# A change to a kernel

A Trainium2 kernel in Tile. Each change is traced through the code before it is run; then its result is given, and at the end why.

## The inputs

From the reference program:

~~~python
D_MODEL = 1024
BATCH = 1
SEQ = 1024
DEPTH = 1
GRID_W = 64
D_MIX = D_MODEL
ATTN_WIDTH = D_MIX // 2
REC_WIDTH = D_MIX - ATTN_WIDTH
HEAD_DIM = 128
N_Q_HEADS = ATTN_WIDTH // HEAD_DIM
N_KV_HEADS = 2
KV_GROUPS = N_Q_HEADS // N_KV_HEADS
ROPE_THETA = 10000.0
ROPE_AXIS_DIM = HEAD_DIM // 2
Q_BLOCK = 128
REC_HEAD_DIM = 128
N_REC_HEADS = REC_WIDTH // REC_HEAD_DIM
REC_CHUNK = 64
D_FF = 2816
EPS = 1e-6
IN_SPLITS = (N_Q_HEADS * HEAD_DIM,
             N_KV_HEADS * HEAD_DIM,
             N_KV_HEADS * HEAD_DIM,
             REC_WIDTH,
             REC_WIDTH,
             REC_WIDTH,
             REC_WIDTH,
             REC_WIDTH)
D_IN_MIX = 512 + 256 + 256 + 5 * 512
kernel_name = "hybrid_gqa_hgrn2_macaron_encoder"
_drawn_inputs = setup_inputs
def setup_inputs(seed: int = 0) -> dict:
    key = jax.random.key(seed)
    ks = jax.random.split(key, 16)
    nrm = lambda k, shape, s: jax.random.normal(k, shape, jnp.float32) * s
    gain = lambda k, shape: 1.0 + 0.02 * jax.random.normal(k, shape, jnp.float32)
    return {
        "x": nrm(ks[0], (BATCH, SEQ, D_MODEL), 1.0),
        "ffn1_norm": gain(ks[1], (DEPTH, D_MODEL)),
        "ffn1_w_in": nrm(ks[2], (DEPTH, D_MODEL, 2 * D_FF), D_MODEL ** -0.5),
        "ffn1_w_out": nrm(ks[3], (DEPTH, D_FF, D_MODEL), D_FF ** -0.5),
        "mix_norm": gain(ks[4], (DEPTH, D_MODEL)),
        "w_in_mix": nrm(ks[5], (DEPTH, D_MODEL, D_IN_MIX), D_MODEL ** -0.5),
        "attn_q_norm": gain(ks[6], (DEPTH, HEAD_DIM)),
        "attn_k_norm": gain(ks[7], (DEPTH, HEAD_DIM)),
        "attn_out_norm": gain(ks[8], (DEPTH, ATTN_WIDTH)),
        "rec_lb_logits": nrm(ks[9], (2, DEPTH + 1, REC_WIDTH), 0.5),
        "rec_out_norm": gain(ks[10], (DEPTH, REC_HEAD_DIM)),
        "w_out_mix": nrm(ks[11], (DEPTH, D_MIX, D_MODEL), D_MIX ** -0.5),
        "ffn2_norm": gain(ks[12], (DEPTH, D_MODEL)),
        "ffn2_w_in": nrm(ks[13], (DEPTH, D_MODEL, 2 * D_FF), D_MODEL ** -0.5),
        "ffn2_w_out": nrm(ks[14], (DEPTH, D_FF, D_MODEL), D_FF ** -0.5),
        "final_norm": gain(ks[15], (DEPTH, D_MODEL)),
    }
def setup_inputs(seed=0):
    import zlib
    import numpy as np
    out = dict(_drawn_inputs(seed))
    spreads = {}
    factors = {'ffn1_norm': 4.564,
     'attn_q_norm': 5.253,
     'attn_k_norm': 5.18,
     'attn_out_norm': 5.48,
     'rec_out_norm': 7.65,
     'ffn2_norm': 8.0,
     'final_norm': 2.865}
    for name, (base, spread) in spreads.items():
        noise = np.random.default_rng([zlib.crc32(name.encode()), seed]).standard_normal(out[name].shape)
        drawn = base * np.exp(spread * noise) if base else spread * noise
        out[name] = __import__('jax').numpy.asarray(drawn.astype(out[name].dtype))
    for name, factor in factors.items():
        out[name] = (out[name] * factor).astype(out[name].dtype)
    return out
~~~

## The kernel

This version passes the check below.

~~~python
from contextlib import ExitStack
from itertools import count
import numpy as np
import concourse.bacc as _bacc
import concourse.bass as bass
import concourse.tile as tile
from concourse import mybir
from concourse.bass_utils import run_bass_kernel_spmd as _run
from concourse.masks import make_identity
F32 = mybir.dt.float32
F32R = mybir.dt.float32r
I32 = mybir.dt.int32
U8 = mybir.dt.uint8
AF = mybir.ActivationFunctionType
ALU = mybir.AluOpType
AX = mybir.AxisListType
PSUM = bass.MemoryType.PSUM
P = 128
T = 1024
D = 1024
NT = T // P
NK = D // P
DFF = 2816
NF = DFF // P
HD = 128
NQ = 4
NKV = 2
NREC = 4
NCH = T // P
EPS = 1e-6
RS_SCALE = 2.0 ** -28
RS_MAGIC = 0x5F3759DF - (1 << 23) - (1 << 31)
WHOLE = (slice(0, D),)
HALVES = (slice(0, D // 2), slice(D // 2, D))
LEVELS = (1, 2, 4, 8, 16, 32, 64)
C_AQ, C_AK, C_AV = 0, 512, 768
C_RQ, C_RF, C_RB, C_RI, C_RG = 1024, 1536, 2048, 2560, 3072
class Trunk:
    def __init__(self, ctx, tc, io):
        self.tc, self.nc, self.io = tc, tc.nc, io
        nc = self.nc
        pool = lambda name, **kw: ctx.enter_context(tc.tile_pool(name=name, **kw))
        self.const = pool("const", bufs=1)
        self.gpool = pool("gains", bufs=1)
        self.hpool = pool("h", bufs=4)
        self.wpool = pool("w", bufs=3)
        self.stat = pool("stat", bufs=4)
        self.dpool = pool("scratch", bufs=1, space=bass.MemoryType.DRAM)
        self.ident = self.const.tile([P, P], F32, name="ident")
        make_identity(nc, self.ident)
        self.banks = {}
    def open_psum(self, ctx, prefix, **spec):
        for tag, (bufs, width) in spec.items():
            pool = ctx.enter_context(
                self.tc.tile_pool(name=f"{prefix}_{tag}", bufs=bufs, space=PSUM, reuse_waits="tile")
            )
            self.banks[tag] = (pool, width)
    def ps(self, name, tag="pp"):
        pool, width = self.banks[tag]
        return pool.tile([P, width], F32, name=name, tag=tag)
    def rstd(self, ss, n, width, tag):
        nc = self.nc
        work = self.stat.tile([P, 9, n], F32, name=f"rs_{tag}", tag=f"rs{n}")
        parts = iter(work[:, i, :] for i in range(9))
        v, t, w = next(parts), next(parts).bitcast(I32), next(parts)
        nc.vector.tensor_scalar(v, ss, RS_SCALE / width, RS_SCALE * EPS, ALU.mult, ALU.add)
        nc.vector.tensor_single_scalar(t, v.bitcast(I32), 1, op=ALU.logical_shift_right)
        nc.vector.tensor_scalar(w.bitcast(I32), t, -1, RS_MAGIC, ALU.mult, ALU.add)
        for c in (0.75, 3.0 * 2.0 ** -4, 3.0 * 2.0 ** -10):
            q, y = next(parts), next(parts)
            if n == 1:
                nc.vector.scalar_tensor_tensor(
                    out=q, in0=w, scalar=v, in1=w, op0=ALU.mult, op1=ALU.mult
                )
            else:
                nc.vector.tensor_mul(q, w, w)
                nc.vector.tensor_mul(q, q, v)
            nc.vector.scalar_tensor_tensor(
                out=y, in0=q, scalar=-c, in1=w, op0=ALU.add, op1=ALU.mult
            )
            w = y
        return w
    def split(self, hl, src, lo_engine=None):
        nc = self.nc
        nc.scalar.copy(hl[:, 0, :], src)
        (lo_engine or nc.vector).tensor_sub(hl[:, 1, :], src, hl[:, 0, :].bitcast(F32))
    def gain_row(self, name):
        g = self.gpool.tile([P, D], F32, name=f"g_{name}", tag="gain")
        self.nc.sync.dma_start(g, self.io[name].partition_broadcast(P))
        return g
    def new_h(self, name):
        return [
            [self.hpool.tile([P, NK, 512], F32R, name=f"{name}_{half}_{j}", tag="h") for j in range(2)]
            for half in range(2)
        ]
    def row_rstd(self, x, junk, name, parts=WHOLE):
        n = len(parts)
        ss = self.stat.tile([P, n], F32, name=f"ss_{name}", tag=f"ss{n}")
        for i, cols in enumerate(parts):
            self.nc.scalar.activation(
                junk[:, cols], x[:, cols], AF.Square, accum_out=ss[:, i : i + 1]
            )
        if n == 2:
            self.nc.vector.tensor_add(ss[:, 0:1], ss[:, 0:1], ss[:, 1:2])
        return self.rstd(ss[:, 0:1], 1, D, name)
    def norm_rows(self, x, gain, xn, name, parts=WHOLE, junk=None):
        r = self.row_rstd(x, xn if junk is None else junk, name, parts)
        for cols in parts:
            self.nc.vector.scalar_tensor_tensor(
                out=xn[:, cols], in0=x[:, cols], scalar=r, in1=gain[:, cols],
                op0=ALU.mult, op1=ALU.mult,
            )
    def rows_to_h(self, xn, h, t, name, tag="ph"):
        nc = self.nc
        width = self.banks[tag][1]
        half, c = divmod(t, 4)
        sl = slice(c * P, (c + 1) * P)
        for j in range(D // width):
            pt = self.ps(f"pt_{name}_{t}_{j}", tag)
            n = width // P
            for k in range(n):
                i = (j * n + k) * P
                nc.tensor.transpose(pt[:, k * P : (k + 1) * P], xn[:, i : i + P], self.ident)
            ptv = pt.rearrange("p (k t) -> p k t", t=P)
            hi, lo = (h[half][i][:, j * n : (j + 1) * n, sl] for i in range(2))
            nc.scalar.copy(hi, ptv)
            nc.vector.tensor_sub(lo, ptv, hi.bitcast(F32))
    def load_split(self, src, shape, name, pool=None, tag="whl", lo_engine=None):
        raw = self.wpool.tile([P, 1024], F32, name=f"raw_{name}", tag="raw")
        self.nc.sync.dma_start(raw.rearrange("p (a b) -> p a b", b=shape[1]), src)
        hl = (pool or self.wpool).tile([P, 2, 1024], F32R, name=f"hl_{name}", tag=tag)
        self.split(hl, raw, lo_engine)
        return hl
    def proj_T(self, out, hl, h, half, cols=slice(0, 512)):
        nc = self.nc
        for k in range(NK):
            ks = slice(k * P, (k + 1) * P)
            for i, (a, b) in enumerate(((0, 0), (0, 1), (1, 0))):
                nc.tensor.matmul(
                    out, hl[:, a, ks], h[half][b][:, k, cols],
                    start=(k == 0 and i == 0), stop=(k == NK - 1 and i == 2),
                )
    def ffn(self, name, x, h, pools, done, start=None, mid=None):
        nc, io = self.nc, self.io
        w_in = io[f"{name}_w_in"].rearrange("(k p) c -> p k c", p=P)
        w_out = io[f"{name}_w_out"]
        blocks = [[0, 1], [2, 3]] + [list(range(i, i + 3)) for i in range(4, NF, 3)]
        act, wo = {}, {}
        def up_load(f, where=None, **kw):
            return [
                self.load_split(
                    w_in[:, :, j * DFF + f * P : j * DFF + (f + 1) * P], (NK, P), f"{name}_in_{f}_{j}",
                    where() if where else None, **kw,
                )
                for j in range(2)
            ]
        turn = count()
        def out_pool():
            return pools[f"wo{next(turn) % 3}"]
        def early_pool():
            n = next(turn)
            return pools["wo2" if n == 2 else "w1"]
        def up_half(f, hl, half):
            pg = self.ps(f"{name}_pg_{f}_{half}")
            self.proj_T(pg[:, 0:512], hl[0], h, half)
            self.proj_T(pg[:, 512:1024], hl[1], h, half)
            gated(f, half, pg)
        def gated(f, half, pg):
            if half == 0:
                act[f] = pools["act"].tile([P, 2, T], F32R, name=f"{name}_act_{f}", tag="act")
            sg = pools["tmp"].tile([P, 512], F32, name=f"{name}_sg_{f}_{half}", tag="sg")
            nc.scalar.activation(sg, pg[:, 0:512], AF.Silu)
            nc.vector.tensor_mul(sg, sg, pg[:, 512:1024])
            self.split(act[f][:, :, half * 512 : (half + 1) * 512], sg, nc.gpsimd)
        def up_tile(f):
            hl = up_load(f)
            for half in range(2):
                up_half(f, hl, half)
        def load_out(f):
            src = w_out[f * P : (f + 1) * P, :].rearrange("p (a b) -> p a b", b=1024)
            wo[f] = self.load_split(src, (1, 1024), f"{name}_out_{f}", out_pool())
        def down(block, last):
            for t in range(NT):
                ts = slice(t * P, (t + 1) * P)
                py = self.ps(f"{name}_py_{block[0]}_{t}")
                for d in range(2):
                    ds = slice(d * 512, (d + 1) * 512)
                    for f in block:
                        for i, (a, b) in enumerate(((0, 0), (0, 1), (1, 0))):
                            nc.tensor.matmul(
                                py[:, ds], act[f][:, a, ts], wo[f][:, b, ds],
                                start=(f == block[0] and i == 0), stop=(f == block[-1] and i == 2),
                            )
                for cols in HALVES if last else WHOLE:
                    nc.vector.scalar_tensor_tensor(
                        out=x[t][:, cols], in0=py[:, cols], scalar=0.5, in1=x[t][:, cols],
                        op0=ALU.mult, op1=ALU.add,
                    )
                if last:
                    done(t)
            if last:
                done(NT)
        first, pg = {}, {}
        for half in range(2):
            for quarter in range(2):
                if start:
                    with self.tc.high_priority():
                        start(2 * half + quarter)
                for f in blocks[0]:
                    if half == 0 and quarter == 0:
                        where = out_pool if f == 0 else early_pool if "w1" in pools else None
                        first[f] = up_load(f, where, lo_engine=nc.gpsimd if start else None)
                    if quarter == 0:
                        pg[f] = self.ps(f"{name}_pg_{f}_{half}")
                    for j in range(2):
                        lo = j * 512 + quarter * 256
                        self.proj_T(
                            pg[f][:, lo : lo + 256], first[f][j], h, half,
                            slice(quarter * 256, (quarter + 1) * 256),
                        )
                    if quarter == 1:
                        gated(f, half, pg[f])
        for n, b in enumerate(blocks):
            for f in b:
                load_out(f)
            nxt = blocks[n + 1] if n + 1 < len(blocks) else []
            if nxt:
                up_tile(nxt[0])
            down(b, not nxt)
            for f in nxt[1:]:
                up_tile(f)
            if n == 1 and mid:
                mid()
    def vectors(self, tmp):
        nc, io = self.nc, self.io
        n_lb = 2 * 2 * NREC
        rows = tmp.tile([n_lb + NQ, P], F32, name="rows", tag="xn")
        nc.sync.dma_start(rows[:n_lb, :], io["rec_lb_logits"].rearrange("s j (h p) -> (s j h) p", p=P))
        nc.sync.dma_start(rows[n_lb:, :], io["attn_out_norm"].rearrange("(h p) -> h p", p=P))
        pt = self.ps("rows_T", "ph")
        n = n_lb + NQ
        nc.tensor.transpose(pt[:, :n], rows, self.ident[:n, :n])
        cols = self.const.tile([P, n], F32, name="cols")
        nc.vector.tensor_copy(cols, pt[:, :n])
        self.attn_gain = cols[:, n_lb:n]
        lg = cols[:, :n_lb].rearrange("p (s j h) -> p s j h", j=2, h=NREC)
        mx = self.const.tile([P, 2, 1, NREC], F32, name="lb_max")
        nc.vector.tensor_max(mx, lg[:, :, 0:1, :], lg[:, :, 1:2, :])
        e = self.const.tile([P, 2, 2, NREC], F32, name="lb_exp")
        for j in range(2):
            nc.vector.tensor_sub(e[:, :, j : j + 1, :], lg[:, :, j : j + 1, :], mx)
        nc.scalar.activation(e, e, AF.Exp)
        den = self.const.tile([P, 2, 1, NREC], F32, name="lb_den")
        nc.vector.tensor_add(den, e[:, :, 0:1, :], e[:, :, 1:2, :])
        nc.vector.reciprocal(den, den)
        self.lb = self.const.tile([P, 2, 1, NREC], F32, name="lb")
        nc.vector.tensor_mul(self.lb, e[:, :, 0:1, :], den)
        self.one_lb = self.const.tile([P, 2, 1, NREC], F32, name="one_lb")
        nc.vector.tensor_scalar(self.one_lb, self.lb, -1.0, 1.0, ALU.mult, ALU.add)
        self.masks = self.const.tile([P, len(LEVELS), P], U8, name="masks")
        mf = tmp.tile([P, len(LEVELS), P], F32, name="masks_f", tag="xn")
        nc.sync.dma_start(mf, io["level_masks"].rearrange("l s t -> s l t"))
        nc.vector.tensor_copy(self.masks, mf)
        self.ones = self.const.tile([P, 1], F32, name="ones")
        nc.vector.memset(self.ones, 1.0)
        self.small = {}
        for key in ("attn_q_norm", "attn_k_norm", "rec_out_norm"):
            g = self.const.tile([P, HD], F32, name=f"g_{key}")
            nc.sync.dma_start(g, io[key].partition_broadcast(P))
            self.small[key] = g
        gq = self.small["attn_q_norm"]
        nc.vector.tensor_scalar_mul(gq, gq, HD ** -0.5)
    def scratch(self, name, shape):
        return self.dpool.tile(list(shape), F32, name=f"d_{name}", tag=f"d_{name}")
    def natural(self, h, c0, name, evac):
        nc = self.nc
        w = self.io["w_in_mix"].rearrange("(k p) c -> p k c", p=P)
        hl = [
            self.load_split(w[:, 4 * j : 4 * j + 4, c0 : c0 + 256], (4, 256), f"{name}_w{j}")
            for j in range(2)
        ]
        for half in range(2):
            ps = self.ps(f"{name}_ps{half}").rearrange("p (t c) -> p t c", c=256)
            for tt in range(4):
                ts = slice(tt * P, (tt + 1) * P)
                for k in range(NK):
                    ws = slice((k % 4) * 256, (k % 4 + 1) * 256)
                    for i, (a, b) in enumerate(((0, 0), (0, 1), (1, 0))):
                        nc.tensor.matmul(
                            ps[:, tt, :], h[half][a][:, k, ts], hl[k // 4][:, b, ws],
                            start=(k == 0 and i == 0), stop=(k == NK - 1 and i == 2),
                        )
            evac(half, ps)
    def rec_proj(self, h, n, pools):
        nc = self.nc
        w = self.io["w_in_mix"].rearrange("(k p) c -> p k c", p=P)
        q = pools["q"].tile([P, T], F32, name=f"rq_{n}", tag="q")
        f = pools["f"].tile([P, 2, T], F32, name=f"rf_{n}", tag="f")
        for j, c in enumerate((C_RF, C_RB, C_RQ)):
            c += n * P
            hl = self.load_split(w[:, :, c : c + P], (NK, P), f"rec_w_{n}_{j}")
            ps = self.ps(f"rec_ps_{n}_{j}")
            for half in range(2):
                self.proj_T(ps[:, half * 512 : (half + 1) * 512], hl, h, half)
            if j == 2:
                nc.scalar.copy(q, ps)
            else:
                nc.scalar.activation(f[:, j, :], ps, AF.Sigmoid)
                nc.vector.tensor_scalar(
                    f[:, j, :], f[:, j, :], self.one_lb[:, j, :, n], self.lb[:, j, :, n],
                    ALU.mult, ALU.add,
                )
        return q, f
    def hgrn(self, n, q, f, v, pools, out):
        nc = self.nc
        ff, fb = (f[:, j, :].rearrange("p (b two) -> p b two", two=2) for j in range(2))
        qv = q.rearrange("p (b two) -> p b two", two=2)
        x = pools["x"].tile([P, 3, 2, T], F32, name=f"hx_{n}", tag="x")
        pair = lambda buf, kq: x[:, buf, kq, :].rearrange("p (b two) -> p b two", two=2)
        for fd, buf_even in ((ff, 0), (fb, 1)):
            for par in range(2):
                buf = buf_even if par == 0 else 1 - buf_even
                nc.scalar.activation(
                    pair(buf, 0)[:, :, par], fd[:, :, par], AF.Copy, bias=1.0, scale=-1.0
                )
                nc.vector.tensor_mul(
                    pair(1 - buf, 1)[:, :, par], fd[:, :, par], qv[:, :, par]
                )
        kd = pools["t4"].tile([P, T], F32, name=f"kd_{n}", tag="t4")
        nc.gpsimd.tensor_add(kd, x[:, 0, 0, :], x[:, 1, 0, :])
        pd = self.ps(f"diag_{n}", "ph")
        for c in range(NCH):
            cs = slice(c * P, (c + 1) * P)
            nc.tensor.matmul(pd[:, cs], kd[:, cs], q[:, cs], start=True, stop=True)
        a = pools["A"].tile([P, T], F32, name=f"A_{n}", tag="A")
        nc.scalar.copy(a, pd)
        av = a.rearrange("p (c t) -> p c t", t=P)
        tot, cur = f, 0
        rest = x[:, 1]
        for lv, hw in enumerate(LEVELS):
            now, nxt = x[:, cur], x[:, 2 - cur]
            pl = self.ps(f"lv_{n}_{hw}", "ph")
            for c in range(NCH):
                cs = slice(c * P, (c + 1) * P)
                nc.tensor.matmul(pl[:, cs], now[:, 0, cs], now[:, 1, cs], start=True, stop=True)
            last = hw == LEVELS[-1]
            nq = 2 if last else 4
            nb = T // (nq * hw)
            view = lambda z: z.rearrange("p k (b q h) -> p k b q h", q=nq, h=hw)
            nowv, nxtv, restv = view(now), view(nxt), view(rest)
            swap = slice(1, 2) if last else slice(1, 3)
            grp = lambda z: z[:, :, :, swap, :].rearrange("p k b q h -> p k b (q h)")
            nc.scalar.copy(grp(nxtv), grp(restv))
            tv = tot.rearrange("p d (b q) -> p d b q", q=nq)
            for qd in ((0, 1) if last else (0, 3, 1, 2)):
                dst = (nxtv if qd in (0, 3) else restv)[:, :, :, qd, :]
                src = nowv[:, :, :, qd, :]
                sib = tv[:, :, :, qd ^ 1 : (qd ^ 1) + 1]
                d0 = qd & 1
                if d0 and lv == 0:
                    for k in range(2):
                        nc.vector.tensor_mul(
                            dst[:, k], src[:, k], sib[:, 1 - k].broadcast_to([P, nb, hw])
                        )
                else:
                    nc.vector.tensor_mul(
                        dst, src, sib[:, d0 : d0 + 2].broadcast_to([P, 2, nb, hw])
                    )
            plv = pl.rearrange("p (c t) -> p c t", t=P)
            if last:
                for lo, hi in ((slice(0, hw), slice(hw, P)), (slice(hw, P), slice(0, hw))):
                    nc.scalar.copy(av[lo, :, hi], plv[lo, :, hi])
            else:
                nc.vector.copy_predicated(
                    av, self.masks[:, lv : lv + 1, :].broadcast_to([P, NCH, P]), plv
                )
            nt = T // (2 * hw)
            new = pools["tot"].tile([P, 3, nt], F32, name=f"tot_{n}_{hw}", tag=f"tot{lv % 2}")
            t2 = tot.rearrange("p d (b two) -> p d b two", two=2)
            if lv == 0:
                nc.vector.tensor_mul(new[:, 0:2, :], t2[:, :, :, 0], t2[:, :, :, 1])
                nc.scalar.copy(new[:, 2, :], new[:, 0, :])
            else:
                nc.vector.tensor_mul(new, t2[:, :, :, 0], t2[:, :, :, 1])
            tot, cur = new, 2 - cur
        fk_bq, bk_fq, dead = x[:, cur], rest, x[:, 2 - cur]
        kt = []
        for j, src in enumerate((fk_bq, bk_fq)):
            pt = self.ps(f"ktp_{n}_{j}", "ph")
            for c in range(NCH):
                cs = slice(c * P, (c + 1) * P)
                nc.tensor.transpose(pt[:, cs], src[:, 0, cs], self.ident)
            t = pools["t4"].tile([P, T], F32, name=f"kt_{n}_{j}", tag="t4")
            nc.scalar.copy(t, pt)
            kt.append(t)
        vs = v[:, :, n * HD : (n + 1) * HD]
        for j, order in enumerate((range(NCH - 1), range(NCH - 1, 0, -1))):
            pu = self.ps(f"U_{n}_{j}", "ph")
            prev = None
            for c in order:
                cs = slice(c * P, (c + 1) * P)
                nc.tensor.matmul(pu[:, cs], kt[j][:, cs], vs[:, c, :], start=True, stop=True)
            for c in order:
                cs = slice(c * P, (c + 1) * P)
                to = c + 1 if j == 0 else c - 1
                dst = dead[:, j, to * P : (to + 1) * P]
                if prev is None:
                    nc.vector.tensor_copy(dst, pu[:, cs])
                else:
                    nc.vector.scalar_tensor_tensor(
                        out=dst, in0=prev, scalar=tot[:, j, c : c + 1], in1=pu[:, cs],
                        op0=ALU.mult, op1=ALU.add,
                    )
                prev = dst
        po = self.ps(f"o_{n}", "ph")
        for c in range(NCH):
            cs = slice(c * P, (c + 1) * P)
            terms = [(a[:, cs], vs[:, c, :])]
            if c > 0:
                terms.append((bk_fq[:, 1, cs], dead[:, 0, cs]))
            if c < NCH - 1:
                terms.append((fk_bq[:, 1, cs], dead[:, 1, cs]))
            for i, (l, r) in enumerate(terms):
                nc.tensor.matmul(po[:, cs], l, r, start=(i == 0), stop=(i == len(terms) - 1))
        o = pools["t4"].tile([P, T], F32, name=f"on_{n}", tag="t4")
        self.head_norm(o, po, NCH, self.small["rec_out_norm"], f"rec{n}")
        nc.sync.dma_start(
            out.rearrange("(c p) e -> p c e", p=P), o.rearrange("p (c e) -> p c e", e=HD)
        )
    def head_norm(self, o, ps, n, gain, name):
        nc = self.nc
        nc.scalar.activation(o, ps, AF.Square)
        ov = o.rearrange("p (c e) -> p c e", e=HD)
        ss = self.stat.tile([P, n], F32, name=f"ss_{name}", tag="ss8")
        nc.vector.tensor_reduce(ss, ov, AX.X, ALU.add)
        r = self.rstd(ss, n, HD, name)
        nc.vector.tensor_mul(
            ov, ps.rearrange("p (c e) -> p c e", e=HD), r.unsqueeze(2).broadcast_to([P, n, HD])
        )
        nc.gpsimd.tensor_mul(ov, ov, gain.unsqueeze(1).broadcast_to([P, n, HD]))
    def mixer_in(self, h, pools, d):
        nc = self.nc
        v = pools["v"].tile([P, NCH, 512], F32, name="v_rec", tag="v")
        for c in range(2):
            nc_ = slice(c * 256, (c + 1) * 256)
            self.natural(
                h, C_RI + c * 256, f"ri{c}",
                lambda half, ps: nc.scalar.copy(v[:, half * 4 : half * 4 + 4, nc_], ps),
            )
        def roped(dst, gain, c0, name):
            def evac(half, ps):
                x, xs = (
                    pools["st"].tile([P, T], F32, name=f"{name}{half}_{i}", tag="st") for i in range(2)
                )
                rope = pools["rope"].tile([P, 2, 4, HD], F32, name=f"rope_{name}{half}", tag="rope")
                for j in range(2):
                    nc.sync.dma_start(
                        rope[:, j],
                        self.io["rope"][j][half * 512 : (half + 1) * 512, :].rearrange(
                            "(t p) e -> p t e", p=P
                        ),
                    )
                self.head_norm(x, ps.rearrange("p t c -> p (t c)"), 8, gain, f"{name}{half}")
                xv = x.rearrange("p (a two e) -> p a two e", two=2, e=32)
                sv = xs.rearrange("p (a two e) -> p a two e", two=2, e=32)
                for i in range(2):
                    nc.scalar.copy(sv[:, :, i, :], xv[:, :, 1 - i, :])
                shape = [P, 4, 2, HD]
                cos, sin = (rope[:, j].unsqueeze(2).broadcast_to(shape) for j in range(2))
                x4 = x.rearrange("p (t n e) -> p t n e", n=2, e=HD)
                s4 = xs.rearrange("p (t n e) -> p t n e", n=2, e=HD)
                nc.vector.tensor_mul(x4, x4, cos)
                nc.gpsimd.tensor_mul(s4, s4, sin)
                nc.vector.tensor_add(x, x, xs)
                for i in range(2):
                    tp = half * 2 + i
                    nc.sync.dma_start(
                        dst[tp][:, c0 : c0 + 256].rearrange("(t p) c -> p t c", p=P),
                        x[:, i * 512 : (i + 1) * 512].rearrange("p (t c) -> p t c", c=256),
                    )
            return evac
        def plain(dst, c0, func, name):
            def evac(half, ps):
                x = pools["st"].tile([P, 4, 256], F32, name=f"{name}{half}", tag="st")
                nc.scalar.activation(x, ps, func)
                nc.sync.dma_start(
                    dst[half][:, c0 : c0 + 256].rearrange("(t p) c -> p t c", p=P), x
                )
            return evac
        def aq(c):
            self.natural(h, C_AQ + c * 256, f"aq{c}",
                         roped(d["q"], self.small["attn_q_norm"], c * 256, f"aq{c}"))
        def ak():
            self.natural(h, C_AK, "ak", roped(d["k"], self.small["attn_k_norm"], 0, "ak"))
        def av():
            self.natural(h, C_AV, "av", plain(d["v"], 0, AF.Copy, "av"))
        def rg(c):
            self.natural(h, C_RG + c * 256, f"rg{c}", plain(d["g"], c * 256, AF.Silu, f"rg{c}"))
        fill = [[], [lambda: aq(0)], [lambda: aq(1)], [ak], [av, lambda: rg(0), lambda: rg(1)]]
        qf = self.rec_proj(h, 0, pools)
        for n in range(NREC):
            with self.tc.high_priority():
                self.hgrn(n, *qf, v, pools, d["rec"][n])
            if n + 1 < NREC:
                qf = self.rec_proj(h, n + 1, pools)
            for f in fill[n + 1]:
                f()
    def attention(self, d, pools, gain2, h2):
        nc, io = self.nc, self.io
        s4 = lambda name, tag: pools[tag].tile([P, 1024], F32, name=name, tag=tag)
        w_out = io["w_out_mix"]
        def out_units(r0, name, lo_engine):
            units = []
            for j in range(4):
                r = r0 + j * P
                src = w_out[r : r + P, :].rearrange("p (a b) -> p a b", b=1024)
                where = (pools["wo"], "wo") if j == 3 else (None, "whl")
                units.append(self.load_split(src, (1, 1024), f"{name}{j}", *where, lo_engine=lo_engine))
            return units
        kT = self.hpool.tile([P, 2, NKV, T], F32R, name="kT", tag="h")
        vt = self.hpool.tile([P, 2, 2, 1024], F32R, name="v_attn", tag="h")
        def k_tile(kv):
            raw = s4(f"kraw{kv}", "xn" if kv else "p")
            for tp in range(4):
                nc.sync.dma_start(
                    raw[:, tp * 256 : (tp + 1) * 256].rearrange("p (t e) -> p t e", e=HD),
                    d["k"][tp][:, kv * HD : (kv + 1) * HD].rearrange("(t p) e -> p t e", p=P),
                )
            pt = self.ps(f"kTp{kv}")
            for t in range(NT):
                nc.tensor.transpose(pt[:, t * P : (t + 1) * P], raw[:, t * P : (t + 1) * P], self.ident)
            self.split(kT[:, :, kv, :], pt)
        def v_tiles():
            for j in range(2):
                raw = s4(f"vraw{j}", "p")
                nc.sync.dma_start(
                    raw.rearrange("p (t c) -> p t c", c=256),
                    d["v"][j].rearrange("(t p) c -> p t c", p=P),
                )
                self.split(vt[:, j], raw)
        def q_tile(tp):
            raw = s4(f"qraw{tp}", "p")
            nc.sync.dma_start(
                raw.rearrange("p (t c) -> p t c", c=512), d["q"][tp].rearrange("(t p) c -> p t c", p=P)
            )
            pt = self.ps(f"qTp{tp}")
            for n in range(NQ):
                for tt in range(2):
                    o, i = n * 256 + tt * P, tt * 512 + n * P
                    nc.tensor.transpose(pt[:, o : o + P], raw[:, i : i + P], self.ident)
            qT = pools["qT"].tile([P, 2, 1024], F32R, name=f"qT{tp}", tag="qT")
            self.split(qT, pt)
            return qT
        def softmax(tp, n, tt, qT):
            kv = n // (NQ // NKV)
            nm = f"{tp}_{n}_{tt}"
            qs = slice(n * 256 + tt * P, n * 256 + (tt + 1) * P)
            ps = self.ps(f"s{nm}")
            for j in range(2):
                if j:
                    yield
                ks = slice(j * 512, (j + 1) * 512)
                for i, (a, b) in enumerate(((0, 0), (0, 1), (1, 0))):
                    nc.tensor.matmul(
                        ps[:, ks], qT[:, a, qs], kT[:, b, kv, ks], start=(i == 0), stop=(i == 2)
                    )
            neg_max = self.stat.tile([P, 1], F32, name=f"nmax{nm}", tag="nmax")
            nc.vector.tensor_reduce(neg_max, ps, AX.X, ALU.max, negate=True)
            p = s4(f"p{nm}", "p")
            den = self.stat.tile([P, 1], F32, name=f"den{nm}", tag="den")
            nc.scalar.activation(p, ps, AF.Exp, bias=neg_max, accum_out=den)
            rd = self.stat.tile([P, 1], F32, name=f"rd{nm}", tag="rd")
            nc.vector.reciprocal(rd, den)
            nc.gpsimd.tensor_scalar_mul(p[:, 0:512], p[:, 0:512], rd)
            nc.scalar.mul(p[:, 512:], p[:, 512:], rd)
            yield p
        def transposed(p, out, tp, n, tt, j):
            pt = self.ps(f"ptp{tp}_{n}_{tt}_{j}", "b")
            for t in range(4):
                i = (j * 4 + t) * P
                nc.tensor.transpose(pt[:, t * P : (t + 1) * P], p[:, i : i + P], self.ident)
            src = pt.rearrange("p (s t) -> p s t", t=P)
            hi, lo = (out[j][:, i, :, tt * P : (tt + 1) * P] for i in range(2))
            nc.scalar.copy(hi, src)
            nc.vector.tensor_sub(lo, src, hi.bitcast(F32))
        def values(tp, n, pT, oT, sq):
            kv = n // (NQ // NKV)
            ps = self.ps(f"pv{tp}_{n}", "b")[:, 0:256]
            for st in range(NT):
                j, i4 = divmod(st, 4)
                vs = slice(i4 * 256 + kv * HD, i4 * 256 + (kv + 1) * HD)
                for i, (a, b) in enumerate(((0, 0), (0, 1), (1, 0))):
                    nc.tensor.matmul(
                        ps, vt[:, j, a, vs], pT[j][:, b, i4, :],
                        start=(st == 0 and i == 0), stop=(st == NT - 1 and i == 2),
                    )
            g = self.attn_gain[:, n : n + 1]
            hi = oT[:, 0, n, :]
            nc.scalar.mul(hi, ps, g)
            nc.vector.scalar_tensor_tensor(
                out=oT[:, 1, n, :], in0=ps, scalar=g, in1=hi.bitcast(F32),
                op0=ALU.mult, op1=ALU.subtract,
            )
            if n == 0:
                nc.scalar.activation(sq, ps, AF.Square)
            else:
                s1 = pools["sq"].tile([P, 256], F32, name=f"sq{tp}_{n}", tag="sq")
                nc.scalar.activation(s1, ps, AF.Square)
                nc.gpsimd.tensor_add(sq, sq, s1)
        def project(lhs, units, name, evac):
            for dd in range(2):
                ds = slice(dd * 512, (dd + 1) * 512)
                py = self.ps(f"{name}_{dd}", "o")
                for n in range(4):
                    for i, (a, b) in enumerate(((0, 0), (0, 1), (1, 0))):
                        nc.tensor.matmul(
                            py, lhs(a, n), units[n][:, b, ds],
                            start=(n == 0 and i == 0), stop=(n == 3 and i == 2),
                        )
                evac(ds, py)
        def rec_out(t, units):
            sl = slice(t * P, (t + 1) * P)
            rg = s4(f"rg{t}", "rg")
            for n in range(NREC):
                nc.sync.dma_start(rg[:, n * HD : (n + 1) * HD], d["rec"][n][sl, :])
            hs = slice((t % 4) * P, (t % 4 + 1) * P)
            nc.sync.dma_start(rg[:, 512:], d["g"][t // 4][hs, :])
            x1 = s4(f"x1_{t}", "x1")
            nc.sync.dma_start(x1, d["x1"][t])
            nc.gpsimd.tensor_mul(rg[:, 0:512], rg[:, 0:512], rg[:, 512:])
            pt = self.ps(f"rT{t}", "o")
            for n in range(NREC):
                ns = slice(n * P, (n + 1) * P)
                nc.tensor.transpose(pt[:, ns], rg[:, ns], self.ident)
            rT = pools["rT"].tile([P, 2, 512], F32R, name=f"recT{t}", tag="rT")
            self.split(rT, pt)
            project(
                lambda a, n: rT[:, a, n * P : (n + 1) * P], units, f"py{t}",
                lambda ds, py: nc.vector.tensor_add(x1[:, ds], py, x1[:, ds]),
            )
            nc.sync.dma_start(d["x2"][t], x1)
        def attn_scale(tp, sq):
            pss = self.ps(f"oss{tp}", "o")
            for tt in range(2):
                nc.tensor.matmul(
                    pss[:, tt : tt + 1], sq[:, tt * P : (tt + 1) * P], self.ones, start=True, stop=True
                )
            return self.rstd(pss[:, 0:2], 2, NQ * HD, f"ao{tp}")
        def attn_out(tp, tt, oT, r, units):
            t = tp * 2 + tt
            x = s4(f"x2_{t}", "xs")
            nc.sync.dma_start(x, d["x2"][t])
            project(
                lambda a, n: oT[:, a, n, tt * P : (tt + 1) * P], units, f"pa{t}",
                lambda ds, py: nc.vector.scalar_tensor_tensor(
                    out=x[:, ds], in0=py, scalar=r[:, tt : tt + 1], in1=x[:, ds],
                    op0=ALU.mult, op1=ALU.add,
                ),
            )
            nc.sync.dma_start(d["x3"][t], x)
            return x
        def to_ffn(t, x, xn=None):
            if xn is None:
                xn = pools["xn"].tile([P, D], F32, name=f"xn_n2_{t}", tag="xn")
            self.norm_rows(x, gain2, xn, f"n2_{t}")
            return lambda: self.rows_to_h(xn, h2, t, "n2", "o")
        rec_units = out_units(NQ * HD, "wor", nc.vector)
        seq = [(tp, n, tt) for tp in range(4) for n in range(NQ) for tt in range(2)]
        qT, oT, sq, p, pT, scale = {}, {}, {}, {}, {}, {}
        units, late = None, []
        def stage_a(i):
            tp, n, tt = seq[i]
            if (n, tt) == (0, 0):
                oT[tp] = pools["oT"].tile([P, 2, NQ, 256], F32R, name=f"oT{tp}", tag="oT")
                sq[tp] = pools["sq"].tile([P, 256], F32, name=f"ssq{tp}", tag="ssq")
            return softmax(tp, n, tt, qT[tp])
        def finish_a(i, steps):
            for p[i] in steps:
                pass
        with self.tc.high_priority():
            k_tile(0)
            qT[0] = q_tile(0)
            finish_a(0, stage_a(0))
            v_tiles()
            finish_a(1, stage_a(1))
            k_tile(1)
        for i, (tp, n, tt) in enumerate(seq):
            if i + 2 < len(seq):
                if seq[i + 2][1:] == (0, 0):
                    qT[tp + 1] = q_tile(tp + 1)
                ahead = stage_a(i + 2)
                next(ahead)
            if tt == 0:
                pT[i] = [
                    pools["pt"].tile([P, 2, 4, 256], F32R, name=f"pT{tp}_{n}_{j}", tag="pt")
                    for j in range(2)
                ]
            pair = i - tt
            transposed(p[i], pT[pair], tp, n, tt, 0)
            if i + 2 < len(seq):
                finish_a(i + 2, ahead)
            transposed(p[i], pT[pair], tp, n, tt, 1)
            if tt == 1:
                values(tp, n, pT[pair], oT[tp], sq[tp])
            if i < NT:
                rec_out(i, rec_units)
            if i == NT:
                units = out_units(0, "woa", nc.vector)
            if tp > 0 and (n, tt) in ((1, 0), (1, 1)):
                if tt == 0:
                    scale[tp - 1] = attn_scale(tp - 1, sq[tp - 1])
                x = attn_out(tp - 1, tt, oT[tp - 1], scale[tp - 1], units)
                t = 2 * tp - 2 + tt
                if tp < 3:
                    to_ffn(t, x)()
                else:
                    late.append(x)
        scale[3] = attn_scale(3, sq[3])
        xn = pools["oT"].tile([P, 2, D], F32, name="xn_late", tag="oT")
        for t in (4, 6):
            if t == 6:
                late = [attn_out(3, tt, oT[3], scale[3], units) for tt in range(2)]
            for f in [to_ffn(t + tt, late[tt], xn[:, tt]) for tt in range(2)]:
                f()
def open_pools(ctx, tc, prefix, **spec):
    return {
        key: ctx.enter_context(tc.tile_pool(name=f"{prefix}_{key}", bufs=bufs, reuse_waits="tile"))
        for key, bufs in spec.items()
    }
def trunk_kernel(tc, io):
    nc = tc.nc
    with ExitStack() as ctx:
        k = Trunk(ctx, tc, io)
        k.open_psum(ctx, "all", pp=(2, 1024))
        rows = lambda a: [a[t * P : (t + 1) * P, :] for t in range(NT)]
        d = {key: rows(k.scratch(key, (T, D))) for key in ("x1", "x2", "x3")}
        d["rec"] = [k.scratch(f"rec{n}", (T, HD)) for n in range(NREC)]
        d["q"] = [k.scratch(f"q{i}", (256, 512)) for i in range(4)]
        d["k"] = [k.scratch(f"k{i}", (256, 256)) for i in range(4)]
        d["v"] = [k.scratch(f"v{i}", (512, 256)) for i in range(2)]
        d["g"] = [k.scratch(f"g{i}", (512, 512)) for i in range(2)]
        out, x_in = rows(io["out"]), rows(io["x"])
        ffn_spec = dict(act=4, x=8, xn=2, wo0=1, wo1=1, wo2=1, tmp=1)
        with ExitStack() as c1:
            pools = open_pools(c1, tc, "f1", **ffn_spec)
            k.open_psum(c1, "f1", ph=(2, 1024))
            gain = []
            h = k.new_h("h1")
            hm = k.new_h("hm")
            x = [pools["x"].tile([P, D], F32, name=f"x_{t}", tag="x") for t in range(NT)]
            gain_m = []
            def load_x(t0):
                for t in range(t0, t0 + 4):
                    nc.sync.dma_start(x[t], x_in[t])
                    if t == 0:
                        gain.append(k.gain_row("ffn1_norm"))
            def start(quarter):
                if quarter == 0:
                    load_x(0)
                for t in (2 * quarter, 2 * quarter + 1):
                    pool, tag = (pools["act"], "act") if quarter < 2 else (pools["xn"], "xn")
                    xn = pool.tile([P, D], F32, name=f"xn_n0_{t}", tag=tag)
                    k.norm_rows(x[t], gain[0], xn, f"n0_{t}")
                    k.rows_to_h(xn, h, t, "n0")
                if quarter == 0:
                    load_x(4)
            def mid():
                gain_m.append(k.gain_row("mix_norm"))
                k.vectors(pools["xn"])
            xns = {}
            def to_mixer(t):
                if t < NT:
                    nc.sync.dma_start(d["x1"][t], x[t])
                    xns[t] = pools["xn"].tile([P, D], F32, name=f"xn_n1_{t}", tag="xn")
                    k.norm_rows(x[t], gain_m[0], xns[t], f"n1_{t}", HALVES)
                if t > 0:
                    k.rows_to_h(xns[t - 1], hm, t - 1, "n1")
            k.ffn("ffn1", x, h, pools, to_mixer, start, mid)
        with ExitStack() as c2:
            pools = open_pools(c2, tc, "m1", st=2, t4=2, v=1, x=1, A=1, rope=1, tot=1, q=2, f=2)
            k.open_psum(c2, "m1", ph=(2, 1024))
            k.mixer_in(hm, pools, d)
        with ExitStack() as c3:
            pools = open_pools(
                c3, tc, "m2", pt=3, qT=1, oT=2, xs=2, wo=1, x1=1, rT=1, rg=2, xn=1, p=3, sq=1
            )
            k.open_psum(c3, "m2", b=(2, 512), o=(2, 512))
            gain2 = k.gain_row("ffn2_norm")
            h2 = k.new_h("h2")
            k.attention(d, pools, gain2, h2)
        with ExitStack() as c4:
            pools = open_pools(c4, tc, "f2", act=4, x=8, wo0=1, wo1=1, wo2=1, w1=1, tmp=1)
            k.open_psum(c4, "f2", ph=(2, 1024))
            gain3 = k.gain_row("final_norm")
            x = []
            for t in range(NT):
                xt = pools["x"].tile([P, D], F32, name=f"x3_{t}", tag="x")
                nc.sync.dma_start(xt, d["x3"][t])
                x.append(xt)
            def finish(t):
                if t == NT:
                    return
                parts = HALVES if t == NT - 1 else WHOLE
                junk = k.ps(f"junk_{t}", "ph")
                if t < NT - 2:
                    nc.scalar.mul(x[t], x[t], k.row_rstd(x[t], junk, f"fin_{t}"))
                    nc.gpsimd.tensor_mul(x[t], x[t], gain3)
                else:
                    k.norm_rows(x[t], gain3, x[t], f"fin_{t}", parts, junk)
                for cols in parts:
                    nc.sync.dma_start(out[t][:, cols], x[t][:, cols])
            k.ffn("ffn2", x, h2, pools, finish)
_INS = (
    "x", "ffn1_norm", "ffn1_w_in", "ffn1_w_out", "mix_norm", "w_in_mix", "attn_q_norm", "attn_k_norm",
    "attn_out_norm", "rec_lb_logits", "rec_out_norm", "w_out_mix", "ffn2_norm", "ffn2_w_in",
    "ffn2_w_out", "final_norm",
)
def shape_constants():
    f = np.float32
    t = np.arange(T)
    inv = f(10000.0) ** (-np.arange(0, 64, 2, dtype=f) / f(64))
    ar = (t // 64).astype(f)[:, None] * inv[None, :].astype(f)
    ac = (t % 64).astype(f)[:, None] * inv[None, :].astype(f)
    cos = np.concatenate([np.cos(ar), np.cos(ar), np.cos(ac), np.cos(ac)], axis=1)
    sin = np.concatenate([-np.sin(ar), np.sin(ar), -np.sin(ac), np.sin(ac)], axis=1)
    i = np.arange(P)
    masks = [
        ((i[:, None] // (2 * h)) == (i[None, :] // (2 * h))) & ((i[:, None] // h) != (i[None, :] // h))
        for h in LEVELS
    ]
    return {
        "rope": np.stack([cos, sin]).astype(f),
        "level_masks": np.stack(masks).astype(f),
    }
def layout(inputs):
    arrays = {}
    for name in _INS:
        a = np.asarray(inputs[name])
        arrays[name] = np.ascontiguousarray(a if name == "rec_lb_logits" else a[0])
    arrays.update(shape_constants())
    return arrays
def kernel(**inputs):
    nc = _bacc.Bacc("TRN2", target_bir_lowering=False, num_devices=1)
    arrays, io = {}, {}
    for name, a in layout(inputs).items():
        arrays[f"in_{name}"] = a
        io[name] = nc.dram_tensor(
            f"in_{name}", a.shape, mybir.dt.from_np(a.dtype), kind="ExternalInput"
        ).ap()
    io["out"] = nc.dram_tensor("out_x", (T, D), F32, kind="ExternalOutput").ap()
    with tile.TileContext(nc, schedule_with_timeline_sim=True) as tc:
        trunk_kernel(tc, io)
    r = _run(nc, [arrays], core_ids=[0])
    return r.results[0]["out_x"].reshape(1, T, D)
~~~

## The check

Each version is built for the chip and then run in the instruction-level simulator with its race detector on. The run must end, and the outputs must be finite and agree with the reference within bounds. A version can fail by a data race, a semaphore race, a deadlock, NaN or inf, wrong values, a read of memory that it has not written, or a refusal by the build. The simulator fills memory that was never written with NaN and refuses most reads of bytes that still belong to an earlier tile. Tile gives a tile its slot at its first write; tiles of one tag take their slots in the order in which the code first writes them, while other ready work may be reordered; a deadlock over slots is found when the kernel is built.

## Change 1, to the kernel above

~~~diff
--- before.py
+++ after.py
@@ -706,7 +706,7 @@
                 rec_out(i, rec_units)
             if i == NT:
                 units = out_units(0, "woa", nc.vector)
-            if tp > 0 and (n, tt) in ((1, 0), (1, 1)):
+            if tp > 0 and (n, tt) in ((1, 0), (2, 0)):
                 if tt == 0:
                     scale[tp - 1] = attn_scale(tp - 1, sq[tp - 1])
                 x = attn_out(tp - 1, tt, oT[tp - 1], scale[tp - 1], units)
~~~

### Trace

1. The diff has one hunk, in the main loop of `attention`. The guard `(n, tt) in ((1, 0), (1, 1))` becomes `((1, 0), (2, 0))`. It touches which trips call `attn_scale` and `attn_out`, hence the `"o"` PSUM tiles, the `"xs"` and `"xn"` tiles, `sq`, `oT`, rows of `d["x2"]` and `d["x3"]`, columns of `h2`, and the list `late`. No shape or tag is altered.

2. `seq` runs `tp` over 4, `n` over 4, `tt` over 2, so i = 8*tp + 2*n + tt. The old guard fired for tp = 1 at i = 10 and 11, with tt = 0 and 1. The new one fires at i = 10 and 12, both with tt = 0. The body takes its row from `t = 2 * tp - 2 + tt`.
   - tp = 1: t = 0 at i = 10, and t = 0 again at i = 12.
   - tp = 2: t = 2 at i = 18, and t = 2 again at i = 20.
   - tp = 3: t = 4 at i = 26, and t = 4 again at i = 28; both results go to `late`.

   Rows 1, 3 and 5 are therefore never visited by this body.

3. Does anything else visit them? After the loop, `late = [attn_out(3, tt, oT[3], scale[3], units) for tt in range(2)]` gives t = 6 and 7. The only store to `d["x3"]` is `nc.sync.dma_start(d["x3"][t], x)` in `attn_out`. So `d["x3"]` receives rows 0, 2, 4, 6 and 7 (0, 2 and 4 twice). Rows 1, 3 and 5 of the scratch stay unwritten.

4. `h2` next. `rows_to_h` writes `h[half][i][:, j * n : (j + 1) * n, sl]` with `half, c = divmod(t, 4)` and `sl` of 128 columns. In the loop t = 0 writes half 0 columns 0:128, and t = 2 writes half 0 columns 256:384, each twice. The tail writes `t + tt` for t = 4 and 6: half 1 gets c = 0, 1, 2, 3. The tail call for t = 5 uses `late[1]`, which is another tile of row 4, so its columns hold finite but wrong data. Half 0 columns 128:256 and 384:512 have no writer at all, in either the high or the low tile.

5. Could the build deadlock before any of that runs? The tight tag is `"ssq"`, with one slot. `sq[1]` is first written in `values(1, 0, ...)` at i = 9 and needs `sq[0]` released; the last reader of `sq[0]` is now the second `attn_scale(0, sq[0])` at i = 12, where it was i = 10. The passing kernel already needed its reader to be scheduled ahead, so the question is whether the longer reach closes a cycle.
   - The `"o"` tiles ahead of the second read are `oss0`, the two `pa0` tiles, the two `pt_n2_0` tiles, and those of earlier `rec_out` calls. They need `oT[0]`, `units` (loaded at i = 8), `d["x2"][0]`, `xs` (two slots), `xn` (one slot, last used by `kraw1`) and the first two `h2` tiles.
   - The `"h"` tag has four slots: `kT` and `vt` take two, and the half 0 tiles of `h2` take the other two once `hm` is finished.
   - None of these depends on `sq[1]`, nor on the `"b"` slot that `pv1_0` keeps meanwhile. No cycle appears. For tp = 3 the same chain needs one `xs` slot freed by a `to_ffn` call of t = 2, which also stands earlier in order.

6. `oT` has two slots. `oT[2]` is first written in `values(2, 0, ...)` at i = 17, after the last reader of `oT[0]` at i = 12, so it is not blocked. The repeated writes of `d["x3"][0]` and of the `h2` columns are ordinary write-after-write dependencies on tiles and are ordered by Tile's semaphores. No race follows from them.

7. The readers of the gaps are in `ffn2`. With `start` absent, the first quarter calls `self.proj_T(..., slice(quarter * 256, (quarter + 1) * 256))` with half 0 and quarter 0. That matmul streams `h[0][b][:, k, 0:256]`, of which 128:256 was never written under `h2`. The slot previously held a tile of `hm`, so those bytes are an earlier tile's leftovers. Separately, the loop `nc.sync.dma_start(xt, d["x3"][t])` over all `NT` rows reads scratch rows 1, 3 and 5, which nobody wrote; the DRAM is filled with NaN. Both happen on every schedule.

8. Ranking: the unwritten reads are certain and precede any comparison of values. The wrong row 5 columns of `h2` would only show at the end, and NaN in the output would be a later effect of the same reads. The forecast is a failure by reading unwritten memory, with NaN as the nearest alternative label.

Verdict before the run: it reads memory that it has not written, or goes out of bounds (chance of passing: 1 in 100).

### Result

The version read memory that it had not written, or went out of bounds.

~~~text
RuntimeError: Attempt to read data for sbuf tensor h2_0_0_8280 (id: 446) accessed memory that's potentially conflicting with
  - hm_1_0_129 (line 93, 
~~~

## Trying a fix

Step 7 found this: `h2_0_0_8280` is read where its bytes still belong to `hm_1_0_129`; the cut message gives line 93 to that entry. The moved trip (2, 0) needs row offset `n - 1`, since `tt` stays 0.

~~~diff
--- before.py
+++ after.py
@@ -708,8 +708,8 @@
                 units = out_units(0, "woa", nc.vector)
             if tp > 0 and (n, tt) in ((1, 0), (2, 0)):
-                if tt == 0:
+                if n == 1:
                     scale[tp - 1] = attn_scale(tp - 1, sq[tp - 1])
-                x = attn_out(tp - 1, tt, oT[tp - 1], scale[tp - 1], units)
-                t = 2 * tp - 2 + tt
+                x = attn_out(tp - 1, n - 1, oT[tp - 1], scale[tp - 1], units)
+                t = 2 * tp - 2 + n - 1
                 if tp < 3:
                     to_ffn(t, x)()
~~~

Trips i = 10, 12, 18, 20, 26 and 28 now give rows 0 to 5 once each, and the tail gives 6 and 7, so `d["x3"]` and `h2` are complete. `sq` is again read only at n = 1. The new risk is the longer life of `oT[tp - 1]` and `scale[tp - 1]`, yet both are last read before their slots are wanted again. No tile is added, so a pass is likely. Chance of passing: 94 in 100.

The patched version passed the check.

The run confirms that rows 0 to 5 from the loop, with rows 6 and 7 from the tail, suffice for the check; the patched version was not run on a chip. The patch cures the fault and gives up nothing of the change. "`sq` is again read only at n = 1" is false: `values` also reads it at n = 1, 2 and 3, in `nc.gpsimd.tensor_add(sq, sq, s1)`. By the code the guard could be mended instead, with `(2, 1)`; untested.

## Why change 1 failed

The rule that decides the case is the checker's, and it stands in the message: most reads of bytes still owned by an earlier tile are refused, this matmul's among them. A tile takes over a slot at its first write, but only the columns written since hold its data. Before the change the pair `(1, 0), (1, 1)` let `tt` run over 0 and 1, so the loop reached every row of half 0 before `ffn2` read it.

On a chip the output would be wrong (not run): by the code, the matmuls would consume stale `hm` values.

The trace in hindsight. Step 4 decided it by finding the columns without a writer, and step 7 named the reader and the `hm` leftovers that the message confirms. Step 5's doubt over the single `"ssq"` slot is settled for the build: a program was produced and run. The second fault, rows 1, 3 and 5 of `d["x3"]` loaded without being written, does not appear in the message; nor do the wrong row 5 columns of `h2`. The patched version has neither, since `attn_out` there runs once for each of the eight rows.

To carry over. When a loop guard is changed while the body derives its row from a loop variable, list the rows the body visits and compare them with the columns that the later matmuls and loads read.
